# A change to a kernel

A Trainium2 kernel in raw Bass. Each change is traced through the code before it is run; then its result is given, and at the end why.

## The inputs

From the reference program:

~~~python
D_MODEL = 1024
BATCH = 1
SEQ = 256
DEPTH = 1
GRID_W = 64
CTX_LEN = 256
D_MIX = D_MODEL
D_FOURIER = D_MIX // 4
FOURIER_GROUPS = 4
D_FG = D_FOURIER // FOURIER_GROUPS
HEAD_DIM = 64
NA_HEADS = (D_MIX // 2) // HEAD_DIM
D_NA = NA_HEADS * HEAD_DIM
D_CONV = D_MIX - D_FOURIER - D_NA
CONV_WIDTH = 3
D_IN_PROJ = D_FOURIER + 3 * D_NA + 3 * D_CONV
NA_KH = 8
NA_KW = 16
NA_QB = 16
NA_KB = 32
N_GROUPS = 4
EXPERTS_PER_GROUP = 8
N_EXPERTS = N_GROUPS * EXPERTS_PER_GROUP
TOP_K = 2
D_EXPERT = 512
EPS = 1e-6
NEG_INF = -1e30
DEPTH_2 = 2
N_MIXERS = 4
D_FF = 2816
NORM_EPS = 1e-6
GN_EPS = 1e-5
ROPE_THETA = 10000.0
Q_BLOCK = 128
NEG_INF_2 = -1e30
A_HEADS = 16
A_HEAD_DIM = 64
A_PATTERNS = ((128, 1), (512, 4), (2048, 16))
A_GROUPS = len(A_PATTERNS)
A_WIDTH = A_GROUPS * A_HEADS * A_HEAD_DIM
B_HEADS = 16
B_NOPE = 64
B_ROPE = 32
B_QK = B_NOPE + B_ROPE
B_VDIM = 64
B_Q_RANK = 384
B_KV_RANK = 256
C_HEADS = 8
C_KDIM = 128
C_VDIM = 256
C_CHUNK = 128
D_WIDTH = 1024
LRU_C = 8.0
def setup_inputs(seed=0):
    out = dict(first_inputs(seed))
    for name, value in second_inputs(seed + 1).items():
        if name != "x":
            out[name + "_2"] = value
    return out
def setup_inputs(seed=0):
    import zlib
    import numpy as np
    out = dict(_drawn_inputs(seed))
    spreads = {}
    factors = {'rpb': 8.0,
     'b_rg': 8.0,
     'b_re': 5.021,
     'a_q_gain_2': 6.367,
     'a_k_gain_2': 6.363,
     'b_q_a_gain_2': 7.284,
     'b_kv_a_gain_2': 4.251,
     'b_q_gain_2': 8.0,
     'b_k_gain_2': 7.244}
    for name, (base, spread) in spreads.items():
        noise = np.random.default_rng([zlib.crc32(name.encode()), seed]).standard_normal(out[name].shape)
        drawn = base * np.exp(spread * noise) if base else spread * noise
        out[name] = __import__('jax').numpy.asarray(drawn.astype(out[name].dtype))
    for name, factor in factors.items():
        out[name] = (out[name] * factor).astype(out[name].dtype)
    return out
~~~

## The kernel

This version passes the check below. Parts that the changes do not touch are left out, as marked.

~~~python
import math
from contextlib import ExitStack
import numpy as np
import concourse.bass as bass
from concourse import mybir
ALU = mybir.AluOpType
ACT = mybir.ActivationFunctionType
AX = mybir.AxisListType
f32 = mybir.dt.float32
f32r = mybir.dt.float32r
i32 = mybir.dt.int32
D = 1024
KT = D // 128
T = 256
# ... lines 15 to 39 left out
EXPERTS, N_GROUPS = 32, 4
EPG = EXPERTS // N_GROUPS
CAP = 64
PAIR_STEPS = EXPERTS // 2
ROUNDS = T // CAP
# ... lines 45 to 54 left out
def keep_warm(e, M, bank, count):
    for _ in range(count):
        e.matmul(M.PS[:, bank, 0:128], M.ID[:], M.ID[:], start=True, stop=True)
# ... lines 58 to 71 left out
def norm_and_transpose(nc, M, n, kind, banks, late):
# ... lines 73 to 79 left out
    def turn(n4):
        t, q, _ = halves(n4)
        if n:
            e.wait_ge(M.x_ready, 4 * n + n4 + 1)
        elif n4 == 0:
            e.wait_ge(M.moe.fin, 1)
# ... lines 86 to 103 left out
    def square_of_sum(which, t):
        a.wait_ge(M.moe.fin, 1 if which == 0 else 2 + t)
# ... lines 106 to 136 left out
    def pool():
# ... lines 138 to 143 left out
        for t in range(NT):
# ... lines 145 to 152 left out
            if kind == "latent":
                for q, width in enumerate((B_QR, B_KVR)):
                    p.tensor_scalar(M.RSQ[:, 2 * t + q:2 * t + q + 1], r, width ** -0.5, None, ALU.mult).then_inc(M.rows_made, 1)
    def dve():
        if n == 0:
            late.first_low()
            for k in range(KT // 2):
                low(k)
            v.wait_ge(M.mix.cx_in, 32)
            for t in range(NT):
                v.tensor_tensor(M.XNF[:, t], X[:, t], M.NFR, ALU.mult).then_inc(M.moe.fin, 1)
            for k in range(KT // 2, KT):
                low(k)
            late.second_low()
            return
        for n4 in range(3):
            M.add[n - 1](n4)
        late.low()
        for k in range(KT // 2):
            low(k)
        M.add[n - 1](3)
        if between:
            late.second_low()
        for k in range(KT // 2, KT):
            low(k)
        if not between:
            late.second_low()
    def pe():
        for n4 in range(2 if n else 0, 3):
            turn(n4)
# ... lines 183 to 193 left out
def ffn(nc, M, n_norm, f, w_in, w_out, raw_free):
# ... lines 195 to 229 left out
    def act():
# ... lines 231 to 240 left out
        def chunk(j, i, further=True):
            silu(j, i)
            if further:
# ... lines 244 to 253 left out
        chunk(0, FF_TWICE - 1, further=False)
        M.after(n_norm).first_high()
        silu(1, FF_TWICE - 1)
    def dve():
        def dn_low(j, i):
            v.wait_ge(s.dn_hi[j], i + (u0 + 1))
            v.tensor_tensor(dn(M.LO, j), dn(M.RAW, j), dn(M.HI, j).bitcast(f32),
                            ALU.subtract).then_inc(s.dn_lo[j], 1)
        def hidden(j, i, first=False):
            v.wait_ge(s.gu_used[j], i + (u0 + 2))
            if first:
                v.wait_ge(M.row_out, f + 2)
            v.tensor_tensor(halved(M.GS[:, j]), FIRST if first else halved(GU[j]),
                            M.ROW.unsqueeze(1).broadcast_to([128, 2, T]), ALU.mult).then_inc(s.gs_done[j], 1)
            v.wait_ge(s.silu[j], i + (u0 + 1))
            v.wait_ge(s.dn_used[j], i + (u0 + 1))
            v.tensor_tensor(M.H[:, j], M.SG[:, j], M.GS[:, j, T:2 * T], ALU.mult).then_inc(s.h_done[j], 1)
            v.wait_ge(s.hh_done[j], i + (u0 + 1))
            v.tensor_tensor(M.HL[:, j], M.H[:, j], M.HH[:, j].bitcast(f32), ALU.subtract).then_inc(s.hl_done[j], 1)
        def chunk(j, i, first=False, further=True):
            hidden(j, i, first=first)
            if further:
                gu_low(j, i + 1)
            dn_low(1 - j, i + j)
        dn_low(0, 0)
        chunk(0, 0, first=True)
        if f == 0:
            v.wait_ge(M.mix.rs, 10)
            v.wait_ge(M.turned, 4)
            v.wait_ge(M.moe.fin, 3)
            for t in range(NT):
                v.tensor_scalar(X[:, t], M.XNF[:, t], M.RSB[:, t:t + 1], None, ALU.mult).then_inc(M.x_ready, 2)
        with v.Fori(1, FF_TWICE - 1) as i:
            chunk(1, i - 1)
            chunk(0, i)
        chunk(1, FF_TWICE - 2)
        chunk(0, FF_TWICE - 1, further=False)
        M.after(n_norm).first_low()
        hidden(1, FF_TWICE - 1)
    def add(n4):
        t, _, cols = halves(n4)
# ... lines 295 to 298 left out
    def pe():
# ... lines 300 to 304 left out
        def gate_up(j, i, first=False, between=None):
            e.wait_ge(s.gu_lo[j], i + (u0 + 2))
            e.wait_ge(s.gs_done[j], i + (u0 + 1))
            def both(k, low):
                for q in range(2):
                    for n, (w, x) in enumerate([(M.HI, XL)] if low else [(M.HI, XH), (M.LO, XH)]):
# ... lines 311 to 314 left out
            for q in range(0 if first else 2):
                for k in range(KT):
                    for n, (w, x) in enumerate([(M.HI, XH), (M.HI, XL), (M.LO, XH)]):
# ... lines 318 to 322 left out
        def down(j, i, first=False, last=False):
            e.wait_ge(s.dn_lo[j], i + (u0 + 2))
            e.wait_ge(s.hh_done[j] if last else s.hl_done[j], i + (u0 + 1))
            for n4 in range(4):
                t, _, cols = halves(n4)
                for n, (h, w) in enumerate([(M.HH, M.HI), (M.HH, M.LO), (M.HL, M.HI)]):
# ... lines 329 to 351 left out
def dilated(nc, M, n_norm, w_in, w_out, raw_free):
# ... lines 353 to 392 left out
    def project(i, j, q, t, ks=range(KT), first=False, between=None):
# ... lines 394 to 399 left out
        def each(k, low):
            for n, (x, w) in enumerate([(M.XL, M.HI)] if low else [(M.XH, M.HI), (M.XH, M.LO)]):
# ... lines 402 to 405 left out
        for k in () if first else ks:
            for n, (x, w) in enumerate([(M.XL, M.HI), (M.XH, M.LO), (M.XH, M.HI)]):
# ... lines 408 to 429 left out
    def inverse_rms(i, j, q):
        cols = slice(12 * q, 12 * q + 12)
        p.wait_ge(s.nr, i * 28 + (14 * j + 7 * q + 2))
        p.sem_inc(M.passed, 1)
# ... lines 434 to 490 left out
    def shifted(i, j, t):
        for h in range(2):
            v.wait_ge(t_.sc_full, softmax_of(i, j, t, h if t == 0 else 1) + 1)
            v.sem_inc(M.passed, 1)
# ... lines 495 to 511 left out
    def turn_weights(i, j, f):
# ... lines 513 to 515 left out
        for h in range(2):
# ... lines 517 to 519 left out
            for at, (col, _, _) in enumerate(blocks(f)):
# ... lines 521 to 528 left out
    def weighted(i, j, f):
# ... lines 530 to 533 left out
        for at, (_, kt, g) in enumerate(blocks(f)):
# ... lines 535 to 568 left out
        for (lo, hi), wait, sem in ((EARLY, raw_free[0], s.w_in[0]), (LATE, raw_free[1], M.late_in)):
# ... lines 570 to 572 left out
        for wait in raw_free:
# ... lines 574 to 645 left out
    def dve():
        def body(i, j, bi, bj, following, first=False):
            if not first:
                shifted(bi, bj, 0)
            low(i, j, 1)
            if not first:
                divided(bi, bj, 0)
                shifted(bi, bj, 1)
                divided(bi, bj, 1)
            square_sums(i, j, 0)
            if first:
                low(i, j, 2)
            rope_norm(i, j, 0)
            if not first:
                low(i, j, 2)
            square_sums(i, j, 1)
            rope_norm(i, j, 1)
            if following:
                low(*following, 0)
            else:
                low_out(0)
            if not first:
                output_low(bi, bj)
        body(0, 0, 0, 0, (0, 1), first=True)
        body(0, 1, 0, 0, (1, 0))
        with v.Fori(1, LAST) as i:
            body(i, 0, i - 1, 1, (i, 1))
            body(i, 1, i, 0, (i + 1, 0))
        body(LAST, 0, LAST - 1, 1, (LAST, 1))
        body(LAST, 1, LAST, 0, None)
        for t in range(NT):
            shifted(LAST, 1, t)
            divided(LAST, 1, t)
        for r in range(3):
            low_out(1, r, r + 1)
        M.after(n_norm).first_low()
    M.add.append(lambda n4: add_output(M, s, v, n4, PS[:, n4, :]))
    M.y_done.append((s.y_done, 4))
    def pe():
# ... lines 685 to 708 left out
        def out(n, ks):
            q, t = divmod(n, 2)
            for k in ks:
                tokens = slice(128 * t, 128 * t + 128)
                if k < SPLIT_ROWS:
                    at = slice(D * (k % 3) + 512 * q, D * (k % 3) + 512 * q + 512)
                    for c, (o, w) in enumerate([(OTH, M.HI), (OTH, M.LO), (OTL, M.HI)]):
# ... lines 716 to 770 left out
def add_output(M, s, v, n4, y):
    t, _, cols = halves(n4)
    v.wait_ge(s.y_done, n4 + 1)
    v.tensor_tensor(M.X[:, t, cols], y, M.X[:, t, cols], ALU.add).then_inc(M.x_ready, 1)
def latent(nc, M, n_norm, w_in, w_q_up, w_kv_up, w_out, raw_free):
# ... lines 776 to 891 left out
    def inverse_rms(m):
        p.wait_ge(s.nr, summed(m))
        p.sem_inc(M.passed, 1)
# ... lines 895 to 930 left out
    def shifted(m):
        for h in range(2):
            if m:
                v.wait_ge(t_.pt_full, FILLS + 2 * (m - 1) + h + 1)
            for t in range(NT):
                v.wait_ge(t_.sc_full, softmax_of(m, h, 1) + 1)
                v.sem_inc(M.passed, 1)
# ... lines 938 to 953 left out
    def turn_weights(m):
        for h in range(2):
# ... lines 956 to 960 left out
            for n, (t, col) in enumerate(((0, 0), (1, 0), (1, 128))):
# ... lines 962 to 969 left out
    def weighted(m):
        e.wait_ge(t_.o_free, OUTS + m)
        e.wait_ge(t_.pt_done, FILLS + 2 * m + 2)
        for n, (t, kt) in enumerate(((0, 0), (1, 0), (1, 1))):
# ... lines 974 to 996 left out
        for (lo, hi), wait, sem in ((EARLY, raw_free[0], s.w_in[0]), (LATE, raw_free[1], M.late_in)):
            wait(sp, 0)
            sp.dma_start(down_chunk(M.RAW, 0)[:, lo:hi], w_in_v[:, 0, lo:hi]).then_inc(sem, 16)
        for wait in raw_free:
# ... lines 1001 to 1010 left out
    def act():
        for t in range(NT):
            a.wait_ge(s.c_full, t + 1)
            a.wait_ge(M.rows_made, M.rows_before[n_norm] + 2 * t + 2)
            for q, n in enumerate((B_QR, B_KVR)):
# ... lines 1016 to 1054 left out
    def dve():
        n = Chain(v, s.nr)
        for t in range(NT):
            v.wait_ge(s.c_rs, t + 1)
            n.add(v.tensor_scalar(KPE[:, t], PS[:, 2 * t + 1, B_KVR:B_KVR + B_ROPE], M.RS[:, t:t + 1], None, ALU.mult))
            for q, (lo, hi) in enumerate(((0, B_QR), (B_QR, B_QR + B_KVR))):
                v.tensor_scalar(C[:, t, lo:hi], PS[:, 2 * t + q, 0:hi - lo], M.RSB[:, 2 * t + q:2 * t + q + 1],
                                M.RS[:, t:t + 1], ALU.mult, ALU.mult).then_inc(s.cn, 1)
        key_tables(n)
        rotate(0)
        square_sums(0)
        scale(0)
        rotate(1)
        square_sums(1)
        for n in range(PAIRS):
            if n + 1 < PAIRS:
                scale(n + 1)
            shifted(n)
            if n >= 2:
                output_low(n - 2)
            if n + 2 < PAIRS:
                rotate(n + 2)
            divided(n, 0)
            divided(n, 1)
            if n + 2 < PAIRS:
                square_sums(n + 2)
            if 1 <= n <= SPLIT_ROWS:
                row_low(n - 1)
        M.after(n_norm).first_low()
    M.add.append(lambda n4: add_output(M, s, v, n4, YB[n4]))
    M.y_done.append((s.y_done, 4))
    def pe():
        for c in range(2):
            e.wait_ge(s.w_lo[c], MIX_LOADS + 1)
            for t in range(NT):
                if (c, t) == (0, 0):
                    def each(k, low):
                        for q, (lo, hi) in enumerate(COLS):
                            for n, (x, w) in enumerate([(M.XL, M.HI)] if low else [(M.XH, M.HI), (M.XH, M.LO)]):
# ... lines 1094 to 1099 left out
                for q, (lo, hi) in enumerate(COLS):
                    for kk in range(KH):
                        k = KH * c + kk
                        for n, (x, w) in enumerate([(M.XL, M.HI), (M.XH, M.LO), (M.XH, M.HI)]):
# ... lines 1104 to 1108 left out
        keep_warm(e, M, 5, 8)
# ... lines 1110 to 1117 left out
        def out(n, ks):
            q, t = divmod(n, 2)
            for k in ks:
                e.wait_ge(t_.o_free, OUTS + k + 1)
                tokens, cols = slice(128 * t, 128 * t + 128), slice(512 * q, 512 * q + 512)
                if k < SPLIT_ROWS:
                    e.wait_ge(s.w_lo[0], MIX_LOADS + 2 + k)
                    for c, (o, w) in enumerate([(M.XH, M.HI), (M.XH, M.LO), (M.XL, M.HI)]):
# ... lines 1126 to 1132 left out
        keep_warm(e, M, 5, 9)
# ... lines 1134 to 1175 left out
def rope_tables(nc, M):
# ... lines 1177 to 1183 left out
    def dve():
        n = Chain(v, s.ch)
        v.wait_ge(M.small_in, M.n_small)
        n.add(v.tensor_copy(M.POSF[:], M.POS[:]))
        n.wait()
        for t in range(NT):
            n.add(v.tensor_scalar(ANG[:, t], M.FREQ[:], M.POSF[:, t:t + 1], None, ALU.mult))
        n.wait()
        for which, quarter in enumerate((0.0, 0.25)):
            tr, cs = TURNS[:, which], CS[:, which]
            n.add(v.tensor_scalar(tr, ANG[:], 1 / two_pi, quarter, ALU.mult, ALU.add))
            n.wait()
            n.add(v.tensor_scalar(tr, tr, magic, None, ALU.add))
            n.wait()
            n.add(v.tensor_scalar(tr, tr, magic, None, ALU.subtract))
            n.wait()
            n.add(v.scalar_tensor_tensor(cs, tr, -c1, ANG[:], ALU.mult, ALU.add))
            n.wait()
            n.add(v.scalar_tensor_tensor(cs, tr, -c2, cs, ALU.mult, ALU.add))
            n.wait()
            n.add(v.tensor_scalar(cs, cs, quarter * two_pi, 3.1415925, ALU.add, ALU.min))
            n.wait()
            n.add(v.tensor_scalar(cs, cs, -3.1415925, None, ALU.max))
            n.wait()
        v.sem_inc(s.reduced, 1)
        v.wait_ge(s.sines, 1)
        n = Chain(v, s.ch, n.n)
        for t in range(NT):
            for q in range(2):
                for sin_lo, sin_hi, fl, g0, w, tab_c, tab_s in (
                        (0, 1, 0, 0, 32, M.ROPE_A[:, t, 0, q], M.ROPE_A[:, t, 1, q]),
                        (0, 1, 32, 64, 16, M.ROPE_B[:, t, q, B_NOPE:B_QK], M.ROPE_B[:, t, q, B_QK:])):
                    gains = M.HG[:, 160 * q:160 * q + 160]
                    g1 = gains[:, 0:32] if w == 32 else gains[:, 128:144]
                    g2 = gains[:, 32:64] if w == 32 else gains[:, 144:160]
                    cos, sin = CS[:, 1, t, fl:fl + w], CS[:, 0, t, fl:fl + w]
                    n.add(v.tensor_tensor(tab_c[:, 0:w], g1, cos, ALU.mult))
                    n.add(v.tensor_tensor(tab_c[:, w:2 * w], g2, cos, ALU.mult))
                    n.add(v.scalar_tensor_tensor(tab_s[:, 0:w], g2, -1.0, sin, ALU.mult, ALU.mult))
                    n.add(v.tensor_tensor(tab_s[:, w:2 * w], g1, sin, ALU.mult))
            n.add(v.tensor_tensor(M.ROPE_B[:, t, 0, 0:B_NOPE], M.HG[:, 64:128], M.HG[:, 224:288], ALU.mult))
        n.wait()
# ... lines 1226 to 1304 left out
def first_mixer(nc, M, A, rope_act, rope_dve):
# ... lines 1306 to 1317 left out
    def uses():
        order = [(0, 0), (1, 0), (0, 1), (1, 1)]
        order += [(c, side) for c in range(2, len(CHUNKS)) for side in range(2 if CHUNKS[c][1] == "v" else 1)]
        for n, (c, side) in enumerate(order):
            yield n, c, CHUNKS[c][1], CHUNKS[c][2], side
    USES = list(uses())
    assert len(USES) == N_USES
    LAST_USE = {c: n for n, c, *_ in USES}
# ... lines 1326 to 1336 left out
    def sync():
        sp.dma_start(M.CRAW[:], A["conditions"]).then_inc(s.c_in, 16)
        for to, what in ((M.POS, A["positions"]), (M.FREQ, A["freq"]), (M.HG, A["head_gains"]), (M.ID, A["identity"]), (M.GC, A["gains"])):
# ... lines 1340 to 1347 left out
        sp.dma_start(M.MASK[:, 0:1504], A["constants"]).then_inc(M.small2, 16)
        sp.dma_start(M.WF, A["w_fourier"].rearrange("(k p) n -> p k n", p=128)).then_inc(M.small2, 16)
        sp.dma_start(M.WR, A["w_router"].rearrange("(k p) n -> p k n", p=128)).then_inc(M.small2, 16)
        sp.dma_start(M.BR[0:1], A["b_router"]).then_inc(M.small2, 16)
# ... lines 1352 to 1369 left out
    def pool():
# ... lines 1371 to 1382 left out
        for g0 in range(KT):
            p.dma_start(M.N2[16 * g0:16 * g0 + 16], A["gains"][:, GC_N2 + g0:GC_N2 + g0 + 1]
                        .rearrange("(p k) a -> p (k a)", k=KT), allow_slow_non_contiguous=True).then_inc(M.moe.rows_in, 16)
        for g, first, dst in ((1, 2, M.SH2), (2, 0, M.MSC[:, 2])):
            p.wait_ge(M.ada.mr, 4 * g + 4)
            for half in range(2):
                row = 32 * (first + half)
                p.dma_start(dst[64 * half:64 * half + 64], M.MR[row:row + 1, g, :]).then_inc(M.moe.rows_in, 16)
        p.wait_ge(M.moe.rows_in, 16 * 12)
        p.wait_ge(s.ch, 6)
        p.dma_start(M.GC[:, GC_N1:GC_N1 + KT], A["norm_final"][0:1].rearrange("a (k p) -> p (a k)", p=128),
                    allow_slow_non_contiguous=True).then_inc(M.moe.rows_in, 16)
        p.wait_ge(M.moe.rows_in, 16 * 13)
        p.tensor_tensor(M.GC[:, 0:KT], M.GC[:, 0:KT], M.GC[:, GC_N1:GC_N1 + KT], ALU.mult).then_inc(M.rows_made, 1)
    def act():
# ... lines 1398 to 1423 left out
        def use_out(n):
            _, c, kind, at_, side = USES[n]
# ... lines 1426 to 1483 left out
    def dve():
# ... lines 1485 to 1532 left out
        def sum_rows(count):
            for _ in range(count):
# ... lines 1535 to 1570 left out
        r = Chain(v, M.moe.rt)
        v.wait_ge(M.moe.rows_in, 16 * 12)
# ... lines 1573 to 1575 left out
        v.wait_ge(M.small2, 64)
# ... lines 1577 to 1580 left out
        v.wait_ge(M.moe.lg_full, 1)
        r.add(v.tensor_tensor(M.BROW[0:1], PS[0:1, 7, 0:N_GROUPS + EXPERTS], M.BR[0:1], ALU.add))
        v.wait_ge(M.moe.lg_full, 2)
        r.add(v.tensor_copy(M.BALL, PS[:, 7, 64:64 + N_GROUPS + EXPERTS]))
        for n4 in range(4):
# ... lines 1586 to 1598 left out
    def pe():
# ... lines 1600 to 1618 left out
        keep_warm(e, M, 5, 18)
        def use_half(n, m):
            _, c, kind, at_, side = USES[n]
# ... lines 1622 to 1626 left out
            for k in range(KT):
                if m == 0 and n in (0, 2):
                    e.wait_ge(s.xl, KT * side + k + 1)
                for q, (w, x) in enumerate([(hi, xh), (hi, xl), (lo, xh)]):
# ... lines 1631 to 1667 left out
        def fourier_channels():
            e.wait_ge(M.small2, 64)
# ... lines 1670 to 1675 left out
        def fourier_positions():
            e.wait_ge(s.fo_done, 2)
            for kc in range(2):
                for n, (t, q) in enumerate([(0, 0), (0, 1), (1, 0), (1, 1)]):
# ... lines 1680 to 1693 left out
        def router_row():
            e.wait_ge(M.small2, 64)
# ... lines 1696 to 1698 left out
            mm.then_inc(M.moe.lg_full, 1)
        def router_bias():
            e.wait_ge(M.moe.rt, 5)
            e.matmul(PS[:, 7, 64:64 + NL], M.ONES[0:1, :], M.BROW[0:1], start=True, stop=True).then_inc(M.moe.lg_full, 1)
# ... lines 1703 to 1707 left out
        def router(t):
# ... lines 1709 to 1713 left out
            mm.then_inc(M.moe.lg_full, 1)
# ... lines 1715 to 1749 left out
        for n4 in range(4):
            t, q = divmod(n4, 2)
            for at, k in enumerate((2, 3, 4, 5, 0, 1, 6, 7)):
# ... lines 1753 to 1770 left out
            if n4 == 2:
                e.wait_ge(s.xu, 4)
                e.wait_ge(M.moe.rt, 6)
# ... lines 1774 to 1781 left out
        keep_warm(e, M, 4, 19)
    return sync, act, pool, dve, pe
def experts(nc, M, A):
    e, a, v, sp, p, s = nc.tensor, nc.scalar, nc.vector, nc.sync, nc.gpsimd, M.moe
# ... lines 1786 to 1796 left out
    RING_IN = [(M.rope.reduced, 1)] + [(sem, 0) for sem in M.steps.w_in] + [(M.ada.mt, 3)] + \
# ... lines 1798 to 1817 left out
    def passes(first, end):
        s = M.steps
# ... lines 1820 to 1825 left out
        def load(g, m, n):
            to, loaded, _ = place(n, m)
# ... lines 1828 to 1831 left out
        def step_loads(i, q, r, done=0):
            for m in range(done, LOADS):
                n = LOADS * (PAIR_STEPS * r + q) + m
# ... lines 1835 to 1839 left out
        def sync():
            if first == 0:
                for m in range(LOADS):
# ... lines 1843 to 1851 left out
                    if m == 8:
                        sp.wait_ge(M.mix.gb_done, 4)
                        sp.wait_ge(M.moe.rows_in, 16 * 12)
# ... lines 1855 to 1865 left out
            for r in range(first // PAIR_STEPS, end // PAIR_STEPS):
                with sp.Fori(0 if r else 1, PAIR_STEPS // 4) as i:
# ... lines 1868 to 1895 left out
        def act():
            def body(it, par, further=True):
                silu(it)
                if further:
                    gathered(it + 1, 0)
                turned(it, par)
                if further:
# ... lines 1903 to 1912 left out
            body(end - 1, 1, further=False)
# ... lines 1914 to 1922 left out
        def accumulate(it, bank=lambda c: c % 2):
            for c in range(4):
                v.wait_ge(s.sc_full, it * 4 + (c + 1))
                xs = M.X[:, c // 2, 512 * (c % 2):512 * (c % 2) + 512]
                v.tensor_tensor(xs, PS[:, bank(c), :], xs, ALU.add).then_inc(s.acc, 1)
# ... lines 1928 to 1945 left out
        def accumulate_last(it):
            for n in range(4):
# ... lines 1948 to 1950 left out
                v.tensor_tensor(xs, PS[:, t, :], xs, ALU.add).then_inc(s.acc, 1)
        def dve():
            def body(it, par, starting=False, further=True):
                hidden(it)
                if not starting:
                    accumulate(it - 1)
                if further:
                    v.wait_ge(s.cm_full, it + 1)
                    hot(it + 2, par)
                y_out(it, par)
            hot(first, 0)
            hot(first + 1, 1)
            if first == 0:
                counts()
            v.wait_ge(M.mix.gb_done, 4)
            body(first, 0, starting=True)
            with v.Fori(first // 2, end // 2 - 2) as i:
                body(i * 2 + 1, 1)
                body(i * 2 + 2, 0)
            body(end - 3, 1)
            body(end - 2, 0, further=False)
            left = None if first else any_left(v)
            hidden(end - 1)
            accumulate(end - 2, bank=lambda c: 2 + c)
            y_out_last(end - 1, 1)
            accumulate_last(end - 1)
            v.wait_ge(s.acc, 4 * end)
            return left
# ... lines 1979 to 1996 left out
        def gate_up(i, q4):
            it = i * 4 + q4
            at_least(e, s.h_done, it)
            if not isinstance(it, int) or it > 1:
                e.wait_ge(s.acc, it * 4 - 4)
# ... lines 2002 to 2011 left out
        def scatter_ahead(it, par):
            e.wait_ge(s.yl_done, it + (1 + extra))
            for c in range(4):
                for n, y in enumerate((YSH, YSL)):
# ... lines 2016 to 2018 left out
        def scatter_last(it, par):
            for n in range(4):
# ... lines 2021 to 2023 left out
                if n >= 2:
                    e.wait_ge(s.acc, it * 4 + (n - 1))
                for part, y in enumerate((YSH, YSL)):
# ... lines 2027 to 2029 left out
        def scatter(it, par):
            e.wait_ge(s.yl_done, it + (1 + extra))
            for c in range(4):
                if c >= 2:
                    e.wait_ge(s.acc, it * 4 + (c - 1))
                for n, y in enumerate((YSH, YSL)):
# ... lines 2036 to 2081 left out
        def pe():
            gather(first, 0)
            gate_up(first // 4, 0)
            gather(first + 1, 1)
            turn(first, 0)
            if first:
                e.wait_ge(s.yl_done, first + extra)
            down_product(first // 4, 0)
            def steps_from(i, ns):
                for n in ns:
                    it = i * 4 + n
                    gate_up(i, n)
                    gather(it + 1, 1 - n % 2)
                    turn(it, n % 2)
                    scatter(it - 1, 1 - n % 2)
                    down_product(i, n)
            if first == 0:
                steps_from(0, range(1, 5))
            with e.Fori(first // 4 or 1, end // 4 - 1) as i:
                steps_from(i, range(1, 5))
            left = None if first else any_left(e)
            steps_from(end // 4 - 1, range(1, 3))
            if first:
                last_step()
            return left
        def last_step():
            it = end - 1
            gate_up(end // 4 - 1, 3)
            scatter_ahead(it - 1, 0)
            turn(it, 1)
            e.wait_ge(s.acc, it * 4 - 2)
            down_product(end // 4 - 1, 3, last=True)
            scatter_last(it, 1)
        return sync, act, dve, pe, last_step
    sync1, act1, dve1, pe1, last_step = passes(0, PAIR_STEPS)
    sync2, act2, dve2, pe2, _ = passes(PAIR_STEPS, ROUNDS * PAIR_STEPS)
    def other_rounds(eng, left, steps):
        with eng.If(left > 0):
            eng.wait_ge(M.steps.acc, 4 * PAIR_STEPS)
            steps()
    def sync():
        sync1()
        def steps():
            sync2()
            sp.wait_ge(M.steps.used, LOADS * ROUNDS * PAIR_STEPS)
        other_rounds(sp, any_left(sp), steps)
        sp.wait_ge(M.steps.used, LOADS * (PAIR_STEPS - 1) + 6)
        sp.dma_start(M.NFR, A["norm_final"]).then_inc(M.mix.cx_in, 16)
    def act():
        for t in range(NT):
            a.wait_ge(M.mix.xu, 4 * t + 4)
            a.wait_ge(M.mix.sq, 4 + t)
            a.activation(M.m_JUNK, M.X[:, t], ACT.Square, accum_out=M.SS[:, t:t + 1]).then_inc(M.mix.sq, 1)
            if t == 0:
                for b in range(2):
                    a.wait_ge(M.mix.turned, KT + b + 1)
                    a.activation(M.XT2[:, 4 * b:4 * b + 4, 0:128], PS[:, 6 + b, :].rearrange("p (k n) -> p k n", k=4),
                                 ACT.Copy).then_inc(M.mix.xh, 1)
        a.wait_ge(M.mix.rs, 6)
        a.activation(XN[:, 1].rearrange("p (k q) -> p k q", k=KT), M.X[:, 1].rearrange("p (q k) -> p k q", k=KT),
                     ACT.Copy, scale=M.RS[:, 1:2]).then_inc(M.mix.xh, 1)
        a.wait_ge(s.ge, 1)
        a.activation(M.GE, M.GE, ACT.Exp).then_inc(s.ex, 1)
        a.wait_ge(s.ed, 1)
        a.activation(M.ED, M.ED, ACT.Exp).then_inc(s.ex, 1)
        act1()
        other_rounds(a, any_left(a), act2)
        M.after(-1).first_high()
    def pool():
        for t in range(NT):
            r = M.RS[:, t:t + 1]
            p.wait_ge(M.mix.sq, 4 + t + 1)
            p.tensor_scalar(r, M.SS[:, t:t + 1], 1 / D, EPS, ALU.mult, ALU.add).then_inc(M.mix.rs, 1)
            p.wait_ge(M.mix.rs, 2 * t + 3)
            p.tensor_tensor(r, r, M.HF[:, 0:1], ALU.pow).then_inc(M.mix.rs, 1)
        p.wait_ge(M.mix.sq, 4 + 2 * NT)
        p.tensor_scalar(M.RSB[:, 0:NT], M.SS[:], 1.0, EPS, ALU.mult, ALU.add).then_inc(M.mix.rs, 1)
        p.tensor_scalar(M.RSB[:, NT:2 * NT], M.SS[:], EPS, EPS, ALU.add, ALU.mult).then_inc(M.mix.rs, 1)
        p.wait_ge(M.mix.rs, 8)
        p.wait_ge(M.mix.sq, 4 + 3 * NT)
# ... lines 2162 to 2168 stand in the diff
            v.tensor_copy(M.XT2[:, 4 * b:4 * b + 4, 128:256], PS[:, b, :].rearrange("p (k n) -> p k n", k=4)).then_inc(M.mix.tm, 1)
        n.wait()
        v.wait_ge(M.mix.rs, 6)
        for t in range(NT):
            v.wait_ge(s.lg_full, t + 3)
            n.add(v.scalar_tensor_tensor(lg[:, t], PS[:, 2 + t, 0:NL], M.RS[:, t:t + 1], M.BALL, ALU.mult, ALU.add))
        n.wait()
        gl, el = lg[:, :, 0:N_GROUPS], lg[:, :, N_GROUPS:]
        MX = M.MX
        by_tile = lambda ap: ap.rearrange("p (t n) -> p t n", t=NT)
        GE, OHG, T4 = by_tile(M.GE), by_tile(M.OHG), by_tile(M.T4)
        EM, T32, OH1, OH2, ED = by_tile(M.EM), by_tile(M.T32), by_tile(M.OH1), by_tile(M.OH2), M.ED
        over = lambda col, w: col.unsqueeze(2).broadcast_to([128, NT, w])
        row = lambda r, w: r.unsqueeze(1).broadcast_to([128, NT, w])
        def step(ins):
            n.add(ins)
            n.wait()
        def first_largest(x, mx, hot, tmp, w):
            step(v.tensor_reduce(mx, x, axis=AX.X, op=ALU.max))
            step(v.tensor_tensor(tmp, x, over(mx, w), ALU.is_equal))
            step(v.tensor_tensor(tmp, tmp, row(M.DESC[:, EXPERTS - w:EXPERTS], w), ALU.mult))
            step(v.tensor_reduce(M.PK, tmp, axis=AX.X, op=ALU.max))
            step(v.tensor_tensor(hot, tmp, over(M.PK, w), ALU.is_equal))
        first_largest(gl, MX[:, 0:2], OHG, T4, N_GROUPS)
        v.tensor_tensor(GE, gl, over(MX[:, 0:2], N_GROUPS), ALU.subtract).then_inc(s.ge, 1)
        step(v.tensor_scalar(T4, OHG, -FAR, FAR, ALU.mult, ALU.add))
        by_group = lambda ap: ap.rearrange("p t (g e) -> p t g e", e=EPG)
        step(v.tensor_tensor(by_group(EM), by_group(el), T4.unsqueeze(3).broadcast_to([128, NT, N_GROUPS, EPG]), ALU.add))
        first_largest(EM, MX[:, 2:4], OH1, T32, EXPERTS)
        step(v.scalar_tensor_tensor(EM, OH1, 2 * FAR, EM, ALU.mult, ALU.add))
        first_largest(EM, MX[:, 4:6], OH2, T32, EXPERTS)
        v.tensor_tensor(ED, MX[:, 4:6], MX[:, 2:4], ALU.subtract).then_inc(s.ed, 1)
        v.tensor_tensor(EM, OH1, OH2, ALU.add).then_inc(s.sel, 1)
        v.wait_ge(s.ex, 1)
        step(v.tensor_reduce(M.GW, GE, axis=AX.X, op=ALU.add))
        step(v.reciprocal(M.GW, M.GW))
        v.wait_ge(s.ex, 2)
        step(v.tensor_scalar(M.P1, ED, 1.0, None, ALU.add))
        step(v.reciprocal(M.P1, M.P1))
        step(v.tensor_tensor(M.P1, M.P1, M.GW, ALU.mult))
        step(v.tensor_tensor(M.P2, M.P1, ED, ALU.mult))
        n.add(v.tensor_tensor(OH1, OH1, over(M.P1, EXPERTS), ALU.mult))
        n.add(v.tensor_tensor(OH2, OH2, over(M.P2, EXPERTS), ALU.mult))
        n.wait()
        n.add(v.tensor_tensor(CW[:, :, 0:EXPERTS], OH1, OH2, ALU.add))
        v.wait_ge(s.rk_full, 1)
        v.wait_ge(s.sel, 1)
        step(v.scalar_tensor_tensor(KEY[:, :, 0:EXPERTS], by_tile(PS[:, 1, 0:64]), 1.0, EM, ALU.add, ALU.mult))
        M.counts_from = 6 + n.n
        left = dve1()
        def rounds():
            m = Chain(v, s.keys)
            for r in range(1, ROUNDS):
                at = slice(EXPERTS * r, EXPERTS * r + EXPERTS)
                m.add(v.tensor_scalar(KEY[:, :, at], KEY[:, :, 0:EXPERTS], -float(CAP * r), None, ALU.add))
# ... lines 2224 to 2232 stand in the diff
            out = PS[:, 1, 32 * t:32 * t + 32]
            e.matmul(out, M.UPPER[:], EM[:, t], start=True, stop=t == 0)
            if t:
                e.matmul(out, M.ONES[:], EM[:, 0], start=False, stop=True)
        for t in range(NT):
            m = e.matmul(PS[0:1, 6, 64:96], M.ONES[:, 0:1], EM[:, t], start=t == 0, stop=t == 1)
        m.then_inc(s.rk_full, 1)
        e.wait_ge(M.mix.gb_done, 4)
# ... lines 2241 to 2253 stand in the diff
        M = Names()
        def sb(name, shape, dtype=f32):
            return c.enter_context(nc.sbuf_tensor(name, shape, dtype))
        def sem(name):
            return c.enter_context(nc.semaphore(name))
        def sems(prefix, names):
            return [sem(prefix + n) for n in names.split()]
        def for_each(n_buffers, prefix, names):
            return [[sem(f"{prefix}{n}{b}") for b in range(n_buffers)] for n in names.split()]
        M.X = sb("X", [128, NT, D])
        M.ID = sb("ID", [128, 128])
        M.GC = sb("GC", [128, N_GC])
        with nc.sbuf_tensor("XH_SLOT", [128, SR], f32) as M.XH_SLOT:
            pass
        M.XH = sb("XH", [128, KT, T], f32r)
        with nc.sbuf_tensor("SPARE", [128, 3072], f32) as M.SPARE:
            pass
        M.XL, M.HH, M.HL = sb("XL", [128, KT, T], f32r), sb("HH", [128, 2, T], f32r), sb("HL", [128, 2, T], f32r)
        M.RAW = sb("RAW", [128, 2, SLOT])
        with nc.sbuf_tensor("SPLIT", [128, 4 * SLOT], f32) as M.SPLIT:
            pass
        M.HI, M.LO = sb("HI", [128, 2, SLOT], f32r), sb("LO", [128, 2, SLOT], f32r)
        with nc.sbuf_tensor("R_MASK", [128, 11776 + N_MASK], f32) as M.R_MASK:
            pass
        with nc.sbuf_tensor("R_SPLIT", [128, 11776], f32r) as M.RR:
            pass
        M.R = sb("R", [128, 11776])
        M.MASK = sb("MASK", [128, N_MASK])
        M.ROPE_A, M.ROPE_B = sb("ROPE_A", [128, NT, 2, 2, AD]), sb("ROPE_B", [128, NT, 2, B_QK + B_ROPE])
        M.SS, M.RS, M.HF = sb("SS", [128, NT]), sb("RS", [128, NT]), sb("HF", [128, 24])
        M.HG, M.FREQ = sb("HG", [128, 320]), sb("FREQ", [128, 48])
        M.POS, M.POSF = sb("POS", [128, NT], i32), sb("POSF", [128, NT])
        M.SSH, M.RSH, M.SSB, M.RSB = sb("SSH", [128, 24]), sb("RSH", [128, 24]), sb("SSB", [128, 4]), sb("RSB", [128, 4])
        M.SS4, M.RS4 = M.SSB, M.RSB
        stats = sb("STATS", [128, 12])
        M.NM, M.SM, M.RC = ([stats[:, 4 * n + b:4 * n + b + 1] for b in range(4)] for n in range(3))
        M.FLAG = sb("FLAG", [1, 1], i32)
# ... lines 2291 to 2306 left out
        M.WF = carve(2, FH, at=11268)
        M.MC, M.CRAW = carve(96), carve(KT, 2)
        M.CS = M.SPARE[:, 2048:2048 + 32 * KT].rearrange("p (k n) -> p k n", k=KT)
        M.MSC, M.SH2, M.ONES = carve(3, KT), carve(KT), carve(128)
        M.N2 = carve(KT)
        M.WR, M.BR = carve(KT, N_GROUPS + EXPERTS), carve(N_GROUPS + EXPERTS)
        M.DFT = M.MASK[:, 0:1280]
        M.UPPER, M.IOTA, M.DESC = M.MASK[:, 1280:1408], M.MASK[:, 1408:1472], M.MASK[:, 1472:1504]
        M.MR = M.R[:, R_SLOTS * SR:R_SLOTS * SR + 1536].rearrange("p (g n) -> p g n", g=3)
        tm = carve(4, T, at=0)
        M.TM = [tm[:, k] for k in range(4)]
        M.JUNK1 = carve(D)
        M.r_ANG, M.r_TURNS, M.r_CS = carve(NT, 48), carve(2, NT, 48), carve(2, NT, 48)
        M.QT0, M.KT0, M.V0 = carve(4, T, at=0), carve(4, 2 * T), carve(4, 512)
        M.FT, M.BT, M.CT0, M.HT0 = carve(2, T), carve(2, T), carve(2, T), carve(2, T)
        M.XN, M.CX = carve(NT, D), carve(NT, D)
        M.mix_XN = M.XN
        M.mix_OT = carve(KT, T, at=7168)
        M.ACC = carve(SR, at=7168)
        M.FA, M.m_PT, M.CHP = carve(2, 512, at=9216), carve(512), carve(2, T + 2)
        M.FOT = carve(512, at=5120)
        M.G2B, M.G1B = carve(D, at=0), carve(D, at=6144)
        M.TMPX = [carve(512, at=2048), carve(512)]
        beside = [M.RAW[:, n // 2, SR + 512 * (n % 2):SR + 512 * (n % 2) + 512] for n in range(4)]
        M.BIAS = beside
        M.BIASZ = M.RAW[:, :, SR:].rearrange("p a (b n) -> p a b n", b=2)[:, :, :, T:]
        M.moe_XN = carve(NT, D, at=1024)
        M.XT2 = carve(KT, T)
        M.XNF = carve(NT, D, at=3072)
        M.XG, M.SGM, M.HM, M.HT, M.YS = carve(KT, 128), carve(512), carve(512), carve(512), carve(D)
        M.OH, M.SW = carve(2, NT, 128), carve(2)
        M.KEY, M.CW = carve(NT, KEYS), carve(NT, KEYS)
        M.SLOT14, M.SLOT18 = carve(SR), arena[:, 6656:6656 + SR]
        M.NFR, M.m_JUNK = M.R[:, 3 * SR:3 * SR + D], M.SLOT14[:, 0:D]
        M.CNT = carve(1)[0:1]
        M.LG = carve(NT * (N_GROUPS + EXPERTS), at=5120)
        M.GE, M.OHG, M.T4 = carve(8), carve(8), carve(8)
        M.EM, M.T32, M.OH1, M.OH2 = carve(64), carve(64), carve(64), carve(64)
        M.MX, M.PK, M.ED, M.GW, M.P1, M.P2 = carve(6), carve(2), carve(2), carve(2), carve(2), carve(2)
        M.WRS, M.BALL, M.BROW = carve(KT, N_GROUPS + EXPERTS, at=5632), carve(N_GROUPS + EXPERTS), carve(N_GROUPS + EXPERTS)
        M.SC2 = carve(KT)
# ... lines 2348 to 2351 left out
        M.a_SC = [[carve(384, at=base), carve(768)], [beyond(0, 384), beyond(384, 768)]]
        M.a_PT = [[carve(384), carve(384)], [beyond(1152, 384), beyond(1536, 384)]]
        M.b_SC, M.b_PT = carve(768, at=base), carve(768)
        base = base + 384 + 768 + 384 + 384
        end[0] = base
        M.a_QK, M.a_SQ, M.a_QR = carve(2, NT, AW), carve(NT, AW), carve(2, NT, AW)
        M.a_QT, M.a_KT, M.a_V = carve(2, GROUPS, T), carve(2, GROUPS, T), carve(2, NT, AW)
        M.b_C, M.b_CT = carve(NT, B_IN, at=base), carve(5, T)
        M.b_PRE, M.b_SQ, M.b_QR = carve(NT, 4, B_QK), carve(NT, 4, B_QK), carve(NT, 4, B_QK)
        M.b_QKT, M.b_WO = carve(4, T)[0:B_QK], carve(D)
        M.b_V = arena[:, end[0]:end[0] + 4 * NT * 2 * B_V].rearrange("p (m t h d) -> p m t h d", m=4, t=NT, h=2)
        carve(4 * NT * 2 * B_V)
        after_b_V = end[0]
        M.GS, M.ROW_SCALE, M.ROW = carve(2, 2 * T, at=5120), carve(NT, 128), carve(T)
        M.SG, M.H = carve(2, T), carve(2, T)
        end[0] = after_b_V
        M.b_SWAP, M.b_KPE, M.b_KA, M.b_KB = carve(NT, 2, B_ROPE), carve(NT, B_ROPE), carve(NT, B_ROPE), carve(NT, B_ROPE)
        M.PS = c.enter_context(nc.psum_tensor("PS", [128, 8, 512], f32))
        M.TRB = M.PTB = [M.PS[:, 6, :], M.PS[:, 7, :]]
        M.OB = M.PS[:, 5, 0:T]
        (M.x_ready, M.squared, M.turned, M.xh_done, M.xl_done, M.rstd, M.rows_made, M.small_in) = \
            sems("", "x_ready squared turned xh_done xl_done rstd rows_made small_in")
        M.small2, M.ones_set, M.out_written = sems("", "small2 ones_set out_written")
        M.late_in = sem("late_in")
        M.att = Names()
        (M.att.sc_full, M.att.sc_read, M.att.exp_done, M.att.recip, M.att.p_ready, M.att.pt_full, M.att.pt_done, M.att.pv_done) = \
            sems("t_", "sc_full sc_read exp_done recip p_ready pt_full pt_done pv_done")
        M.att.o_free, = sems("t_", "o_free")
        M.ffn = Names()
        M.ffn.y_done, = sems("f_", "y_done")
        (M.ffn.gu_in, M.ffn.dn_in, M.ffn.gu_hi, M.ffn.gu_lo, M.ffn.dn_hi, M.ffn.dn_lo, M.ffn.gu_used, M.ffn.dn_used) = \
            for_each(2, "f_", "gu_in dn_in gu_hi gu_lo dn_hi dn_lo gu_used dn_used")
        M.ffn.silu, M.ffn.gs_done, M.ffn.h_done, M.ffn.hh_done, M.ffn.hl_done = for_each(2, "f_", "silu gs_done h_done hh_done hl_done")
        M.dil = Names()
        (M.dil.y_done, M.dil.wo_in, M.dil.fb_full, M.dil.fb_free, M.dil.nr, M.dil.rs, M.dil.qt_full, M.dil.qt_done) = \
            sems("a_", "y_done wo_in fb_full fb_free nr rs qt_full qt_done")
        M.dil.w_in, M.dil.w_hi, M.dil.w_lo = for_each(2, "a_", "w_in w_hi w_lo")
        M.lat = Names()
        (M.lat.y_done, M.lat.wo_in, M.lat.fb_full, M.lat.squares, M.lat.nr, M.lat.rs, M.lat.c_full, M.lat.c_out) = \
# ... lines 2391 to 2409 left out
        M.moe = Names()
        (M.moe.ge, M.moe.ed, M.moe.ex, M.moe.sel, M.moe.counted, M.moe.rt, M.moe.lg_full, M.moe.rk_full) = \
            sems("e_", "ge ed ex sel counted rt lg_full rk_full")
        M.moe.fin, M.moe.keys, M.moe.rows_in = sems("e_", "fin keys rows_in")
        M.steps = Names()
        (M.steps.oh, M.steps.xg_full, M.steps.xg_done, M.steps.silu, M.steps.h_done, M.steps.ht_full, M.steps.ht_done, M.steps.cm_full) = \
            sems("s_", "oh xg_full xg_done silu h_done ht_full ht_done cm_full")
        (M.steps.cm_done, M.steps.yh_done, M.steps.yl_done, M.steps.y_done, M.steps.sc_full, M.steps.acc) = \
            sems("s_", "cm_done yh_done yl_done y_done sc_full acc")
        M.steps.used, = sems("s_", "used")
        M.steps.w_in, = for_each(3, "s_", "w_in")
        M.passed = sem("passed")
        M.n_small = 16 * 5
        def router_read(sp):
            sp.wait_ge(M.moe.lg_full, 4)
            sp.wait_ge(M.mix.sq, 4 + NT)
        M.router_read = router_read
        def after_experts(sp, j):
            sp.wait_ge(M.steps.used, LOADS * (PAIR_STEPS - 1) + 2 * j)
# ... lines 2429 to 2437 left out
        mixer = first_mixer(nc, M, A, *rope_tables(nc, M))
        M.XN = M.moe_XN
        moe = experts(nc, M, A)
        M.OT, M.JUNK = ot, junk
        M.add, M.turn, M.y_done = [], [], []
        phases, all_parts = [], []
        M.RSQ = M.SSH[:, 12:16]
        kinds = ("ffn", "dilated", "ffn", "ffn", "latent", "ffn")
        M.ffn_before = [n + 1 for n, kind in enumerate(kinds[:-1]) if kind == "ffn"]
# ... lines 2447 to 2450 left out
        for n, kind in enumerate(kinds):
# ... lines 2452 to 2467 left out
            phases.append((sync, n_act, act, n_pool, pool, n_dve, dve, n_pe, pe))
        block = c.enter_context(nc.Block())
        @block.sync
        def _(sp):
            mixer[0]()
            moe[0]()
            for n, (sync, *_) in enumerate(phases):
                sync()
                if n == 0:
                    sp.wait_ge(M.x_ready, 4)
                    sp.dma_start(M.MASK[:], A["mask"]).then_inc(M.small2, 16)
            for n4 in range(4):
                t, _, cols = halves(n4)
                sp.wait_ge(M.x_ready, 24 + n4 + 1)
                sp.dma_start(out[128 * t:128 * t + 128, cols], M.X[:, t, cols]).then_inc(M.out_written, 16)
            sp.wait_ge(M.out_written, 64)
        @block.scalar
        def _(a):
            a.dma_start(M.X[:], A["x"].rearrange("(t p) n -> p t n", p=128)).then_inc(M.mix.x_in, 16)
            mixer[1]()
            moe[1]()
            for _, norm, act, *_ in phases:
                norm()
                act()
        @block.gpsimd
        def _(p):
            p.memset(M.HF[:], -0.5).then_inc(M.ones_set, 1)
            p.memset(M.ONES, 1.0).then_inc(M.ones_set, 1)
            p.memset(M.MR, 0.0).then_inc(M.ones_set, 1)
            p.memset(M.CS, 0.0).then_inc(M.ones_set, 1)
            p.wait_ge(M.ones_set, 4)
            mixer[2]()
            moe[2]()
            for _, _, _, norm, pool, *_ in phases:
                norm()
                pool()
        @block.vector
        def _(v):
            for j in range(2):
                v.sem_inc(M.ffn.h_done[j], 1)
# ... lines 2508 to 2532 stand in the diff
    given = {name: np.asarray(value) for name, value in inputs.items()}
    def columns(vector):
        return vector.reshape(-1, 128).T
    def on_all(row):
        return np.broadcast_to(row, (128, row.shape[-1]))
    def two(name):
        return given[name].reshape(given[name].shape[1:])
    zero_or_far = lambda ok: np.where(ok, 0.0, FAR).astype(np.float32)
    q, k = np.arange(T)[:, None], np.arange(T)[None, :]
    gap = q - k
    bands = [zero_or_far((gap >= 0) & (gap % dilation == 0) & (gap <= window)) for window, dilation in ((128, 1), (512, 4), (2048, 16))]
    causal = zero_or_far(gap >= 0)
    mask = np.concatenate([b[:128, :128] for b in bands] + [b[128:] for b in bands] + [causal[:128, :128], causal[128:]], axis=1)
    freq = np.concatenate([10000.0 ** (-np.arange(32) * 2.0 / 64), 10000.0 ** (-np.arange(16) * 2.0 / 32)])
    n64, n256 = np.arange(64), np.arange(T)
    angle64 = 2 * np.pi * ((n64[:, None] * n64[None, :]) % 64) / 64
    angle256 = 2 * np.pi * ((n256[:, None] * n256[None, :]) % T) / T
    both = lambda m: np.kron(np.eye(2), m)
    tiles = lambda m: m.reshape(NT, 128, T).transpose(1, 0, 2).reshape(128, NT * T)
    norm = 1 / math.sqrt(64 * T)
    constants = np.concatenate([both(np.cos(angle64)), both(np.sin(angle64)), tiles(np.cos(angle256) * norm),
                                tiles(-np.sin(angle256) * norm), np.triu(np.ones((128, 128)), 1),
                                on_all(np.arange(64.0)[None]), on_all(np.arange(32.0, 0.0, -1.0)[None])], axis=1)
    row, col = n256 // 64, n256 % 64
    start = np.clip(col - 8, 0, 64 - 16)[:, None]
    inside = (col[None, :] >= start) & (col[None, :] < start + 16)
    bias = two("rpb")[:, row[None, :] - row[:, None] + 7, np.clip(col[None, :] - col[:, None] + 15, 0, 30)]
    bias = np.where(inside[None], bias, np.float32(FAR))
    A = dict(
        x=given["x"][0], ctx=given["ctx"][0],
        conditions=np.stack([given["c"][0], given["c_ctx"]], axis=-1).reshape(KT, 128, 2).transpose(1, 0, 2),
        w_ada=two("w_ada"), b_ada=given["b_ada"], w_in=two("w_in"), w_fourier=two("w_fourier"), w_out=two("w_out"),
        w_router=np.concatenate([two("w_rg"), two("w_re")], axis=1),
        b_router=np.concatenate([given["b_rg"], given["b_re"]], axis=1),
        w_gate=two("w_gate"), w_up=two("w_up"), w_down=two("w_down"), norm_final=on_all(given["norm_final"][None]),
# ... lines 2568 to 2583 left out
~~~

## The check

Each version is built for the chip and then run in the instruction-level simulator with its race detector on. The run must end, and the outputs must be finite and agree with the reference within bounds. A version can fail by a data race, a semaphore race, a deadlock, NaN or inf, wrong values, a read of memory that it has not written, or a refusal by the build. The simulator fills memory that was never written with NaN and refuses most reads of bytes that still belong to an earlier tile.

## Change 1, to the kernel above

~~~diff
--- before.py
+++ after.py
@@ -2162,7 +2162,7 @@
         p.tensor_tensor(M.RSB[:, NT:2 * NT], M.RSB[:, NT:2 * NT], M.SSB[:, 0:NT], ALU.add).then_inc(M.mix.rs, 1)
         p.wait_ge(M.mix.rs, 9)
         p.tensor_tensor(M.RSB[:], M.RSB[:], M.HF[:, 0:2 * NT], ALU.pow).then_inc(M.mix.rs, 1)
-    def dve():
+    def dve(further):
         n = Chain(v, s.rt, 6)
         for b in range(2):
             v.wait_ge(M.mix.turned, KT + 2 + b + 1)
@@ -2224,9 +2224,15 @@
                 m.add(v.tensor_copy(CW[:, :, at], CW[:, :, 0:EXPERTS]))
             m.wait()
             dve2()
-        other_rounds(v, left, rounds)
-        v.sem_inc(s.fin, 1)
-    def pe():
+        with v.If(left < 1):
+            v.sem_inc(s.fin, 1)
+            further()
+        with v.Else():
+            v.wait_ge(M.steps.acc, 4 * PAIR_STEPS)
+            rounds()
+            v.sem_inc(s.fin, 1)
+            further()
+    def pe(further):
         e.wait_ge(s.sel, 1)
         EM = M.EM.rearrange("p (t n) -> p t n", t=NT)
         for t in range(NT):
@@ -2241,13 +2247,14 @@
         keep_warm(e, M, 4, 3)
         e.wait_ge(M.mix.xh, 2 * KT + 3)
         left = pe1()
-        with e.If(left > 0):
-            last_step()
+        last_step()
+        with e.If(left < 1):
+            keep_warm(e, M, 2, 4)
+            further()
+        with e.Else():
             e.wait_ge(M.steps.acc, 4 * PAIR_STEPS)
             pe2()
-        with e.Else():
-            last_step()
-            keep_warm(e, M, 2, 4)
+            further()
     return sync, act, pool, dve, pe
 def program(nc, A, out):
     with ExitStack() as c:
@@ -2508,25 +2515,27 @@
                 v.sem_inc(M.ffn.gs_done[j], 1)
                 v.sem_inc(M.ffn.gu_lo[j], 1)
                 v.sem_inc(M.ffn.dn_lo[j], 1)
+            def further():
+                for n, (_, _, _, _, _, norm, dve, _, _) in enumerate(phases):
+                    norm()
+                    if n == 1:
+                        v.wait_ge(M.small2, 80)
+                    dve()
+                for n4 in range(4):
+                    M.add[-1](n4)
             mixer[3]()
-            moe[3]()
-            for n, (_, _, _, _, _, norm, dve, _, _) in enumerate(phases):
-                norm()
-                if n == 1:
-                    v.wait_ge(M.small2, 80)
-                dve()
-            for n4 in range(4):
-                M.add[-1](n4)
+            moe[3](further)
         @block.tensor
         def _(e):
             for j in range(2):
                 e.sem_inc(M.ffn.gu_used[j], 1)
                 e.sem_inc(M.ffn.dn_used[j], 1)
+            def further():
+                for *_, norm, pe in phases:
+                    norm()
+                    pe()
             mixer[4]()
-            moe[4]()
-            for *_, norm, pe in phases:
-                norm()
-                pe()
+            moe[4](further)
 def kernel(**inputs):
     import concourse.bacc as bacc
     from concourse.bass_utils import run_bass_kernel_spmd
~~~

### Trace

1. The hunks in order.
 - `def dve(further)`: a signature change in `experts`.
 - DVE tail: `other_rounds(v, left, rounds)` plus one `v.sem_inc(s.fin, 1)` becomes If/Else. Each arm holds its own `fin` increment and `further()`; the Else arm also has the wait on `M.steps.acc` and `rounds()`.
 - `def pe(further)`: a signature change.
 - PE tail: `last_step()` moves ahead of the branch. The condition flips to `left < 1`, `keep_warm(e, M, 2, 4)` goes to the If arm, and `pe2()` to the Else arm. Both arms end in `further()`.
 - `program`: the DVE and PE phase loops become closures passed to `moe[3]` and `moe[4]`. No buffer, bank, shape or semaphore is added.

2. DVE path with nothing left over (left = 0). Before: `with eng.If(left > 0)` is skipped, then `v.sem_inc(s.fin, 1)`, then the phases. After: `with v.If(left < 1)` is taken, then `fin` is incremented, then `further()`. The stream of executed instructions is the same apart from branches. `fin` reaches 1 once. `norm_and_transpose` with n = 0 then adds one per t in `then_inc(M.moe.fin, 1)`, giving 2 and 3. The readers `a.wait_ge(M.moe.fin, 1 if which == 0 else 2 + t)` and `v.wait_ge(M.moe.fin, 3)` are met exactly as before.

3. DVE path with rounds left over (left ≥ 1). Before: `eng.wait_ge(M.steps.acc, 4 * PAIR_STEPS)`, which is 64, then `steps()`, then `fin`, then the phases. After, in the Else arm: the same wait for 64, `rounds()`, the `fin` increment, `further()`. Identical order. Can `left` be neither above 0 nor below 1? It is tested as an integer against 0 on the other engines (`other_rounds(a, any_left(a), act2)`), and for integers `left < 1` is the exact complement of `left > 0`. The engines therefore agree on the number of rounds: sync and act enter when left > 0, DVE and PE enter their Else arms in the same case.

4. Does the missing `acc` wait in the If arm expose a hazard? `dve1` ends with `v.wait_ge(s.acc, 4 * end)`, end = 16, so 64, outside any branch. The final accumulation into `M.X` is thus complete before `fin` rises on either arm.

5. PE path, left = 0. Before, the Else arm ran `last_step()` and `keep_warm(e, M, 2, 4)`, then the phases. After: `last_step()`, If arm, `keep_warm`, `further()`. Same sequence. Left ≥ 1. Before: `last_step()`, the wait for 64, `pe2()`, then the phases. After: `last_step()`, Else arm, the wait for 64, `pe2()`, `further()`. Same sequence.

6. Which `last_step` is hoisted? `sync1, act1, dve1, pe1, last_step = passes(0, PAIR_STEPS)` binds the first pass's, with end = 16 and it = 15. Inside `pe1`, `if first: last_step()` is false for first = 0, so the step is emitted once, not twice. `steps_from(end // 4 - 1, range(1, 3))` covers steps 13 and 14, and `last_step` does 15. The second `passes` result goes to `_` and runs within `pe2`. Its waits, such as `e.wait_ge(s.acc, it * 4 - 2)` = 58, are fed by DVE's `accumulate_last`, which sits outside the DVE branch. No cycle arises.

7. Is the register `left` still good on PE? It was taken by `any_left(e)` before steps 13 and 14 in the old code too, and those steps already lay between the reading and the If. Now step 15 lies there as well. `last_step` calls `gate_up(end // 4 - 1, 3)` with Python integers, so its indices are static in the printed lines and it opens no loop that would need the register.

8. Is the PSUM bank of `keep_warm(e, M, 2, 4)` contested? It writes bank 2 columns 0 to 127, right after `last_step`, exactly where it did on that arm before. `accumulate_last` reads `PS[:, t, :]`; the line computing t is left out, but the ordering between these two is untouched by the change.

9. `further()` is now traced twice per engine at build time. Does the first trace leave Python state that spoils the second? On DVE, the enumerated `phases` is a list, not a generator, so the second pass sees all six entries. `M.add.append(...)` and `M.y_done.append(...)` stand at the level of `dilated` and `latent`, outside `dve()`, so the second trace appends nothing there. `M.add[n - 1](n4)` and `M.add[-1](n4)` only index.

10. Counters: `n = Chain(v, s.nr)` in `latent` is created inside `dve()`, so each trace starts from zero. The later `for n in range(PAIRS)` rebinds only a local. In `ffn`, all wait targets come from `i + (u0 + 1)` and similar, arithmetic on constants. In `dilated`, `body` takes `(i, j, bi, bj)` and `LAST` explicitly. `add_output` uses `n4 + 1`. `M.counts_from` is set before the branch, once. Bodies of `square_sums`, `rope_norm`, `row_low` and the lines 2452 to 2467 are left out; the printed callers pass plain indices.

11. At run time only one arm executes, so are increments doubled? `x_ready`, `y_done`, `turned` and the rest are incremented by one trace only, so the final store's `sp.wait_ge(M.x_ready, 24 + n4 + 1)` keeps its count. Had the phases also remained after the branch, it would double; the last hunk removes both old loops, so it does not.

12. Name collisions: `body(it, par, starting=False, further=True)` in `passes` and `chunk(..., further=True)` in `ffn` are their own parameters, and neither encloses the new closure. In the closures, `norm, dve` and `norm, pe` are loop locals. The gate `if n == 1: v.wait_ge(M.small2, 80)` is carried over; sync's mask load, the fifth `small2` transfer, follows `x_ready` ≥ 4 from phase 0, which DVE runs ahead of that wait.

13. Is control flow inside an arm legal? `rounds()` and `pe2()` already placed `Fori` loops inside an If in the passing code, and `with e.Else()` was used there; `v.Else()` directly follows its If. Code size roughly doubles for DVE and PE phases. The Trainium skill does not give a limit on program length or branch reach; its pages describe instruction blocks being fetched, which costs time rather than results.

14. Block order: mixer, moe, phases for sync, act and pool are unchanged, and they meet the same semaphore sequence.

15. Weighing: no fault found. The riskiest point is the second tracing of the phases into the Else arm, where hidden builder state could shift a wait target; `n = Chain(v, s.nr)` inside `dve()` and the list `phases` close the printed part. The early `fin` is closed by `v.wait_ge(s.acc, 4 * end)`. The forecast is a pass.

Verdict before the run: it passes the check (chance of passing: 86 in 100).

### Result

The version passed the check. It also gave the right result on a Trainium2 chip.

## Why change 1 passed

A near version failed with a data race:

~~~text
RaceCondition: Single-core race (core 0)
READ(R) without proper synchronization with prior op WRITE(R) that updates d_r_in0 to 128, but this READ only waited on d_r_in0 >= 112. The prior op is SDMA packets on HWDGE queue of SP (qSPDynamicHW) engines 0,1,2,3,4,5,6,7,8,9,10,11,12,13,14,15 (#74 on engine 0).
Prior Instruction I-171 :  SP DMACopy out=[dt.float32@R_set:[[11776, 128], [1, 2048]]] in=[dt.float32@w_down_set+526336:[[4096, 128], [1, 2048]]] queue=qSPDynamicHW mode=Copy oob_is_err=True cce_op=AluOpType.bypass single_packet=False ant_dge_precooked=True  update:S[d_r_in0]+=16
[cut]
~~~

From that version to this one:

~~~diff
--- before.py
+++ after.py
@@ -2531,5 +2531,4 @@
                 e.sem_inc(M.ffn.gu_used[j], 1)
                 e.sem_inc(M.ffn.dn_used[j], 1)
-            mixer[4]()
             def further():
                 for *_, norm, pe in phases:
~~~

Both arms of each new If/Else carry `further()`, so the phases are emitted twice, yet only one arm executes and each increment happens once. What must also stay single is everything outside the arms. On the tensor engine, `mixer[4]()` now stands once, after `def further()` and before `moe[4](further)`.

The near version differs only by one more `mixer[4]()` ahead of `def further()`. Its tensor queue therefore held that engine's whole part of the first mixer twice, while the other engines' queues held theirs once. Semaphore counts have fixed targets: a second copy finds its waits already met and adds its increments again. Its operands or the other engines' permissions then no longer match the contents of the ring in `R`.

The message shows that mismatch. A read of `R` had waited only for `d_r_in0 >= 112`, while the copy of `w_down_set` into `R` (I-171) raises it to 128. The message as printed does not name the reader; likely it is a repeated mixer matmul reading `R` under an old count, or an engine released early by a doubled increment. The rule, from the message, is that a read must be ordered with the write, for instance after its full count by its own wait or by a wait on an engine that has waited for it. The passing order comes from the code's single call.

The trace in hindsight. The forecast was right. The equivalence of each arm with the old order (steps 2 to 6), together with steps 9 to 11 on emitting the phases twice, decided it. Step 11 came nearest to the near version's fault: it checked that the old phase loops were removed, but did not check that `mixer[4]()` is emitted once. One detail of step 6 is false: the count of 58 is not fed by `accumulate_last`, which raises `acc` from 60 to 64, but by `accumulate(end - 2, bank=lambda c: 2 + c)`, which raises it from 56 to 60. That call also sits outside the DVE branch, and `scatter_ahead(it - 1, 0)` feeds it before the wait for 58, so the step's conclusion stands. The recounted figures hold: 64 for `4 * PAIR_STEPS`, 58 for `it * 4 - 2` at it = 15, steps 13 and 14, and 80 as the fifth `small2` transfer. Steps 8 and 10 rested partly on left-out lines. The result settles the doubt about code size in step 13 for this build; the chip run was right too.

To carry over. When a per-engine program is moved into a closure that several branch arms call, check that each arm calls it once and that every call outside the arms is still emitted exactly once on that engine, since a repeated block meets stale semaphore targets and repeats its increments.
